# A change to a kernel

A Trainium2 kernel in Tile. Each change is traced through the code before it is run; then its result is given, and at the end why.

## The inputs

From the reference program:

~~~python
D_MODEL = 1024
BATCH = 1
SEQ = 1024
DEPTH = 1
MEM_LEN = 256
N_MIXERS = 4
GROUP_WIDTH = D_MODEL // N_MIXERS
DIL_HEADS = 4
DIL_HEAD_DIM = GROUP_WIDTH // DIL_HEADS
DIL_BRANCHES = ((128, 1), (512, 4), (2048, 16))
ATTN_BLOCK = 128
RET_HEADS = 4
RET_DK = GROUP_WIDTH // RET_HEADS
RET_DV = GROUP_WIDTH // RET_HEADS
RET_CHUNK = 128
GLA_HEADS = 4
GLA_DV = GROUP_WIDTH // GLA_HEADS
GLA_DK = GLA_DV // 2
GLA_GATE_RANK = 16
GLA_TAU = 16.0
GLA_CHUNK = 64
S5_CH = 16
S5_GROUPS = GROUP_WIDTH // S5_CH
S5_STATE = 64
S5_DT_MIN = 1e-3
S5_DT_MAX = 1e-1
MEM_HEADS = 4
MEM_HEAD_DIM = D_MODEL // MEM_HEADS
D_FF = (8 * D_MODEL + 767) // 768 * 256
DEEPNORM_ALPHA = (2 * DEPTH) ** 0.25
DEEPNORM_BETA = (8 * DEPTH) ** -0.25
LN_EPS = 1e-5
NEG_INF = -1e30
D_IN = sum(IN_SIZES)
kernel_name = 'hybrid_dilated_ret_gla_s5_block'
_first_inputs = setup_inputs
_narrow_inputs = setup_inputs
~~~

The reference program's inputs, by name, type and shape:

~~~text
x: float32 [1, 1024, 1024]
mem: float32 [1, 256, 1024]
w_in: float32 [1, 1024, 2832]
ret_gn_g: float32 [1, 256]
gla_w_gate: float32 [1, 16, 128]
gla_b_gate: float32 [1, 128]
gla_gn_g: float32 [1, 256]
s5_a_re: float32 [1, 16, 64]
s5_a_im: float32 [1, 16, 64]
s5_log_dt: float32 [1, 16]
s5_b_re: float32 [1, 16, 64, 16]
s5_b_im: float32 [1, 16, 64, 16]
s5_c_re: float32 [1, 16, 16, 64]
s5_c_im: float32 [1, 16, 16, 64]
s5_d: float32 [1, 16, 16]
s5_w_glu: float32 [1, 256, 256]
s5_b_glu: float32 [1, 256]
w_mix_out: float32 [1, 1024, 1024]
ln_mix_g: float32 [1, 1024]
ln_mix_b: float32 [1, 1024]
w_mem_q: float32 [1, 1024, 1024]
w_mem_kv: float32 [1, 1024, 2048]
w_mem_o: float32 [1, 1024, 1024]
ln_mem_g: float32 [1, 1024]
ln_mem_b: float32 [1, 1024]
w_ff_gate: float32 [1, 1024, 2816]
w_ff_up: float32 [1, 1024, 2816]
w_ff_down: float32 [1, 2816, 1024]
ln_ff_g: float32 [1, 1024]
ln_ff_b: float32 [1, 1024]
~~~

## The kernel

This version passes the check below. Parts that the changes do not touch are left out, as marked.

~~~python
import math
from contextlib import ExitStack
import numpy as np
import concourse.bass as bass
import concourse.tile as tile
from concourse import mybir
F32 = mybir.dt.float32
F32R = mybir.dt.float32r
I32 = mybir.dt.int32
U8 = mybir.dt.uint8
BF16 = mybir.dt.bfloat16
AF = mybir.ActivationFunctionType
# ... lines 13 to 17 left out
D = 1024
KC = D // P
DFF = 2816
NFF = DFF // P
ALPHA = 2.0 ** 0.25
EPS = 1e-5
WCH = 1024
C4 = 37
NPAIR = NFF // 2
NST = NPAIR - 2
NFIRST = 3
# ... lines 29 to 31 left out
class Kernel:
    def __init__(self, ctx, tc, a):
        self.tc, self.nc, self.a, self.es = tc, tc.nc, a, ctx
        self.c4 = ctx.enter_context(tc.tile_pool(name="c4", bufs=C4))
        self.cst = ctx.enter_context(tc.tile_pool(name="cst", bufs=1))
        self.sp = ctx.enter_context(tc.tile_pool(name="sp", bufs=4))
        self.wp = ctx.enter_context(tc.tile_pool(name="wp", bufs=1))
        self.psx = ctx.enter_context(ExitStack())
        self.ps = self.psx.enter_context(tc.tile_pool(name="ps", bufs=2, space=PSUM))
        dr = ctx.enter_context(tc.tile_pool(name="ydr", bufs=1, space=bass.MemoryType.DRAM))
# ... lines 42 to 45 left out
        self.hdr = [{q: dt(f"h{q}{i}", 512) for q in (HV if i < NST else HC)} for i in range(NPAIR)]
        self.tdr = [{q: dt(f"t{q}{i}", 512) for q in ("T1", "T2", "T3", "T4")} for i in range(NST)]
# ... lines 48 to 72 left out
    def next_w(self, ahead=3):
        while self.wq and len(self.wi) <= ahead:
            self.wi.append(self.loadw(*self.wq.pop(0)))
        return self.wi.pop(0)
    def item(self, name, gen, srcs):
        self.items.append((name, gen, srcs))
# ... lines 79 to 90 left out
    def weave(self, mixer, limit, rate=1.0):
        at = {it[0]: i for i, it in enumerate(self.items)}
# ... lines 93 to 113 left out
    def big(self, s, dt=F32):
        t = self.c4.tile([P, 1024], dt, tag="c4", name=self.nm(s))
        i = self.nc.gpsimd.memset(t[:, 0:2].bitcast(F32), 0.0)
        if self.touch is not None:
            self.order(i, self.touch)
        self.touch = i
        return t
# ... lines 121 to 124 left out
    def split(self, hi, lo, src):
        return (self.nc.scalar.copy(out=hi, in_=src),
                self.nc.vector.tensor_tensor(out=lo, in0=src, in1=hi.bitcast(F32), op=ALU.subtract))
    def split_all(self, parts):
        for hi, lo, src in parts:
            self.nc.scalar.copy(out=hi, in_=src)
        for hi, lo, src in parts:
            self.last = self.nc.vector.tensor_tensor(out=lo, in0=src, in1=hi.bitcast(F32), op=ALU.subtract)
    def loadw(self, src, n=1024):
        raw = self.wp.tile([P, WCH], F32, tag="wraw", name=self.nm("wraw"), bufs=3)
        load = self.nc.sync.dma_start(raw[:, :n], src)
        hi = self.wp.tile([P, WCH], F32R, tag="whi", name=self.nm("whi"), bufs=4)
        lo = self.wp.tile([P, WCH], F32R, tag="wlo", name=self.nm("wlo"), bufs=4)
        self.last_load = (load, *self.split(hi[:, :n], lo[:, :n], raw[:, :n]))
# ... lines 139 to 207 left out
    def last_norm(self, tt, g, b, out):
# ... lines 209 to 218 left out
        nc.vector.tensor_scalar(out=t, in0=m, scalar1=c, scalar2=None, op0=ALU.subtract)
# ... lines 220 to 244 left out
    def new_xT(self, s, ks=range(4)):
        return [{k: self.big(s, F32R) for k in ks} for _ in range(2)]
# ... lines 247 to 249 left out
    def mem_load(self):
        m = [[], []]
        for i in range(2):
            raw = self.wp.tile([P, WCH], F32, tag="wraw", name=self.nm("wraw"), bufs=3)
            self.gate(self.nc.sync.dma_start(raw[:, :1024], self.a["memT"][i]), self.last)
            hi, lo = self.big("memh", F32R), self.big("meml", F32R)
            self.split(hi, lo, raw[:, :1024])
            m[0].append(hi)
            m[1].append(lo)
        self.memT = m
    def fill_kv(self):
        m = self.memT
        mem = lambda k: [m[i][k // 4][:, (k % 4) * 256:(k % 4) * 256 + 256] for i in range(2)]
        self.KT = [[self.big("KT", F32R) for _ in range(2)] for _ in range(2)]
# ... lines 264 to 272 left out
        self.V = [[self.big("V", F32R) for _ in range(2)] for _ in range(2)]
        for cg in range(2):
            w = [self.next_w() for _ in range(4)]
# ... lines 276 to 284 left out
    def load_y(self, k):
        raw = self.big("yraw")
        self.gate(self.nc.sync.dma_start(raw, self.ydr[k]), self.late)
        return raw
    def mix_pre(self, hf, anchor):
        raw = [self.big("yraw") for _ in range(2)]
        for k in range(4, 8):
            self.gate(self.nc.sync.dma_start(raw[k // 2 - 2][:, (k % 2) * 512:(k % 2) * 512 + 512],
                                             self.ydr[k][:, hf * 512:(hf + 1) * 512]), anchor)
        self.yT.append(self.new_xT("yT", (2, 3)))
        for k in range(2):
            self.split(self.yT[hf][0][2 + k], self.yT[hf][1][2 + k], raw[k])
# ... lines 297 to 312 left out
    def fill_mixcd(self):
        self.X = []
        for tt in range(NT):
            self.X.append(self.big("X"))
            self.gate(self.nc.sync.dma_start(self.X[tt], self.a["x"][tt]), self.last)
        for c in range(2):
            w = [self.next_w() for _ in range(2)]
            for tt in range(NT):
                yield from self.mix_part(tt, c, w, range(4, 8), ALPHA, False)
    def fill_mixab(self):
        g, b = self.bcast_row("ln_mix_g"), self.bcast_row("ln_mix_b")
        w = [self.next_w() for _ in range(4)]
        self.x1T = [None, None]
        self.mark = None
        for tt in range(NT):
            if tt % 4 == 0:
                hf = tt // 4
                self.yT[hf] = [{**d, **e} for d, e in zip(self.yT[hf], self.new_xT("yT", (0, 1)))]
# ... lines 331 to 345 left out
    def fill_q(self, hf, h):
        xT = self.x1T[hf]
        q = self.t[f"q{hf}{h}"] = [self.big("q", F32R) for _ in range(2)]
# ... lines 349 to 357 left out
    def mem_scores(self, q, h):
        nc = self.nc
        pp = [self.bank("s").rearrange("p (t m) -> p t m", t=2) for _ in range(2)]
# ... lines 361 to 378 left out
    def mem_turn(self, pm):
        pT = [self.big("pT", F32R) for _ in range(2)]
        ps = [self.tr("pt") for _ in range(2)]
# ... lines 382 to 388 left out
    def mem_pv(self, pT, h):
        o = [self.big("oT", F32R) for _ in range(2)]
        ps = self.two("pv")
        ps = [ps[:, :512], ps[:, 512:]]
        for dt in range(2):
            for mt in range(2):
                c = h * 256 + dt * P
                self.mm3(ps[dt], [self.V[i][mt][:, c:c + P] for i in range(2)],
                         [x[:, mt * 512:(mt + 1) * 512] for x in pT], mt == 0, mt == 1)
        self.split_all([[x[:, dt * 512:(dt + 1) * 512] for x in o] + [ps[dt]] for dt in range(2)])
        return o
    def mem_heads(self, hf):
        pm, o = {}, []
        if hf:
            yield "o0"
        yield f"q{hf}0"
        yield f"q{hf}1"
        def scores(h):
            pm[h] = self.mem_scores(self.t.pop(f"q{hf}{h}"), h)
        scores(0)
        yield 6.0
        pT = self.mem_turn(pm.pop(0))
        yield 2.2
        o.append(self.mem_pv(pT, 0))
        yield f"q{hf}2"
        scores(1)
        yield 6.2
        pT = self.mem_turn(pm.pop(1))
        scores(2)
        yield 0.5
        o.append(self.mem_pv(pT, 1))
        yield 2.5
        pT = self.mem_turn(pm.pop(2))
        yield f"q{hf}3"
        o.append(self.mem_pv(pT, 2))
        self.xt_new(1 - hf)
        t0 = 0 if hf else 4
        self.xt(t0)
        oT = self.t[f"o{hf}"] = [[x[i] for x in o] for i in range(2)]
        w, ps = [self.next_w() for _ in range(4)], self.two("wo")
        self.o_part(ps, oT, w, 0, range(2))
        scores(3)
        self.o_part(ps, oT, w, 0, range(2, 6))
        self.o_part(ps, oT, w, 1, range(3))
        pT = self.mem_turn(pm.pop(3))
        self.o_part(ps, oT, w, 1, range(3, 6))
        o.append(self.mem_pv(pT, 3))
        for i in range(2):
            oT[i].append(o[3][i])
        self.ow = w, ps
        self.xt(t0 + 1)
    def xt_new(self, hf):
        if hf:
            self.x1T[1] = self.new_xT("xT")
        else:
            self.xr, self.xv = {}, {}
    def xt(self, t):
        if self.xr is None:
            self.transpose_x(self.X[t], self.x1T[t // 4], t)
        else:
            self.x2_turn(t)
    def x2_turn(self, t):
        th, c0 = t // 4, (t % 4) * P
        for kh in range(2):
            if t % 4 == 0:
                self.xr[kh, th] = [self.big("xr") for _ in range(2)]
            ps = self.tr("xt")
            for k in range(4):
                kk = 4 * kh + k
                self.tp(ps[:, k, :], self.X[t][:, kk * P:(kk + 1) * P])
            for kp in range(2):
                (self.nc.scalar.copy if t >= 6 else self.copy)(self.xr[kh, th][kp].rearrange("p (k t) -> p k t", k=2)[:, :, c0:c0 + P],
                                                                ps[:, 2 * kp:2 * kp + 2, :])
            if t == 3:
                self.x2_version(f"B{kh + 1}1", self.xr[kh, 0])
    def x2_version(self, name, src):
        v = self.xv[name] = [[self.big("xv", F32R) for _ in range(2)] for _ in range(2)]
        for kp in range(2):
            self.split(v[0][kp], v[1][kp], src[kp])
    def x2_sums(self):
        tt = lambda e, o, a, b, op: [e.tensor_tensor(out=o[i], in0=a[i], in1=b[i], op=op) for i in range(2)]
        v, g = self.nc.vector, self.nc.gpsimd
        b11, b12, b21, b22 = [self.xr[q] for q in ((0, 0), (0, 1), (1, 0), (1, 1))]
        tt(v, b11, b12, b11, ALU.subtract)
        self.x2_version("T1", b11)
        tt(v, b11, b22, b11, ALU.subtract)
        self.x2_version("T2", b11)
        self.qu = [self.big(n) for n in ("gq", "gu2")]
        tt(g, b12, b22, b12, ALU.subtract)
        self.x2_version("B22", b22)
        tt(g, b21, b21, b11, ALU.subtract)
        self.x2_version("T3", b12)
        self.x2_version("T4", b21)
        self.xr = None
    def o_part(self, ps, oT, w, t, ks):
        for k in ks:
            lhs = [oT[i][k // 2][:, (k % 2) * 512 + t * P:(k % 2) * 512 + t * P + P] for i in range(2)]
            r = [x[:, (k % 2) * 512:(k % 2) * 512 + 512] for x in w[k // 2]]
            self.mm3(ps[:, t * 512:(t + 1) * 512], lhs, r, k == 0, k == KC - 1)
    def fill_o(self, hf):
        oT = self.t[f"o{hf}"]
        if hf == 0:
            self.lnm = self.bcast_row("ln_mem_g"), self.bcast_row("ln_mem_b")
        w, pair = self.ow
        for c in range(2):
            if c:
                w = [self.next_w() for _ in range(4)]
            for t in range(4) if c else (2, 0, 3):
                tt = 4 * hf + t
                if t == 0 and not c:
                    for i in range(2):
                        self.o_part(pair, oT, w, i, range(6, KC))
                    for i in range(2):
                        self.residual(self.X[tt + i], slice(0, 512), 0, pair[:, i * 512:(i + 1) * 512], ALPHA)
                    yield 2.6
                    self.xt(2 if hf else 6)
                    yield 0.9
                    continue
                ps = self.bank("wo")
                for k in range(KC):
                    lhs = [oT[i][k // 2][:, (k % 2) * 512 + t * P:(k % 2) * 512 + t * P + P] for i in range(2)]
                    r = [x[:, (k % 2) * 512:(k % 2) * 512 + 512] for x in w[k // 2]]
                    self.mm3(ps, lhs, r, k == 0, k == KC - 1)
                    if k == KC - 1:
                        self.residual(self.X[tt], slice(c * 512, (c + 1) * 512), c, ps, ALPHA)
                        if c:
                            self.layer_norm(self.X[tt], *self.lnm, 2)
                            self.nc.sync.dma_start(self.xdr[tt], self.X[tt])
                    yield 0.65
                if not c and t == 3:
                    self.xt(3 if hf else 7)
                    yield 0.9
                if c and hf and t >= 2:
                    self.xt(tt - 2)
                    yield 0.9
    def memory(self):
        a = self.a
        self.xr = None
        wo = [a["w_o"][c, p] for c in range(2) for p in range(4)]
        self.items, self.fi = [], 0
        for hf in range(2):
            if hf:
                self.item("o0", self.fill_o(0), wo)
            for h in range(4):
                self.item(f"q{hf}{h}", self.fill_q(hf, h), [a["w_q"][2 * h + f] for f in range(2)])
        self.item("o1", self.fill_o(1), wo)
        self.weave(self.mem_heads(0), "q03")
        self.weave(self.mem_heads(1), "q13")
        while self.fill(len(self.items) - 1) is not None:
# ... lines 538 to 544 stand in the diff
        for n, o, x, y in (("T1", b11, b12, b11), ("T3", b12, b22, b12), ("T2", b22, b22, b11), ("T4", b21, b21, b22)):
            nc.gpsimd.tensor_tensor(out=o, in0=x, in1=y, op=ALU.subtract)
            nc.sync.dma_start(self.tdr[i][n], o)
    def versions(self, *raws):
        hi = self.wp.tile([P, WCH], F32R, tag="whi", name=self.nm("whi"), bufs=4)
        lo = self.wp.tile([P, WCH], F32R, tag="wlo", name=self.nm("wlo"), bufs=4)
        for c, raw in zip((0, 512), raws) if len(raws) > 1 else ((0, raws[0]),):
            n = raw.shape[-1]
            self.split(hi[:, c:c + n], lo[:, c:c + n], raw)
        return hi, lo
    def gu_stream(self):
        nc, g = self.nc, self.nc.gpsimd
        wt = lambda: self.wp.tile([P, WCH], F32, tag="wraw", name=self.nm("wraw"), bufs=3)
        def load(t, i, q):
            nc.sync.dma_start(t, self.a["w_gu"][i, q])
            return t
        def sub(o, x, y, op=ALU.subtract):
            g.tensor_tensor(out=o, in0=x, in1=y, op=op)
# ... lines 563 to 583 stand in the diff
    def more_v(self, n):
        while len(self.vi) < n:
            v = next(self.vs, None)
            if v is None:
                break
            self.vi.append(v)
    def next_v(self, ahead=2):
        self.more_v(ahead + 1)
        return self.vi.pop(0)
    def gu_prod(self, ps, name, start):
        w, x = self.next_v(), self.xv[name]
        for m in range(2):
            for k in range(4):
                c = m * 512 + k * P
# ... lines 598 to 605 stand in the diff
        if mid:
            mid()
        for m in self.gu_prod(c, "B21", False):
            if m:
                nc.vector.tensor_tensor(out=h, in0=h, in1=c[1], op=ALU.mult)
            else:
                nc.scalar.activation(out=h, in_=c[0], func=AF.Silu)
        return e1, h
# ... lines 614 to 620 stand in the diff
            tt(v, H(t, m), src[m], H(t, m))
            if m == 0:
                nc.scalar.activation(out=H(t, 0), in_=H(t, 0), func=AF.Silu)
            else:
                tt(v, H(t, 0), H(t, 0), H(t, 1), ALU.mult)
        for m in self.gu_prod(b, "T1", True):
            tt(v, H(q, m), b[m], H(e1, m))
        for m in self.gu_prod(a, "T2", True):
            tt(v, H(u, m), a[m], H(e1, m))
        for m in self.gu_prod(b, "B22", False):
            finish(u, m, b)
        for m in self.gu_prod(a, "T3", False):
            finish(q, m, a)
        a11, a21, a22, a12 = h, H(u, 0), H(q, 0), H(e1, 0)
        d = self.hdr[i]
        st = lambda n, t: nc.sync.dma_start(d[n], t)
        st("A11", a11)
        st("A22", a22)
        if i < NST:
            s1, s2, s3, s4 = H(q, 1), self.half("s2"), H(u, 1), H(e1, 1)
            tt(g, s1, a21, a22)
            st("S1", s1)
            tt(g, s2, s1, a11, ALU.subtract)
            st("S2", s2)
            tt(g, s3, a11, a21, ALU.subtract)
            st("S3", s3)
        else:
            st("A21", a21)
        for m in self.gu_prod(a, "T4", False):
            finish(e1, m, a)
        st("A12", a12)
        if i < NST:
            tt(g, s4, a12, s2, ALU.subtract)
            st("S4", s4)
    def down_stream(self):
        nc = self.nc
        wd = self.a["w_down"]
        for an, bn in self.DOWN:
            for i in range(NST):
                r = self.wp.tile([P, WCH], F32, tag="wraw", name=self.nm("wraw"), bufs=3)
                nc.sync.dma_start(r[:, :512], self.hdr[i][an])
                b = self.tdr[i][bn] if bn[0] == "T" else wd[i + (bn[1] == "2") * NPAIR][
                    :, (bn[2] == "2") * 512:(bn[2] == "2") * 512 + 512]
                nc.sync.dma_start(r[:, 512:], b)
                yield self.versions(r)
# ... lines 666 to 689 stand in the diff
            self.X.append(self.big("X"))
            nc.sync.dma_start(self.X[t], self.xdr[t])
        g, b = self.bcast_row("ln_ff_g"), self.bcast_row("ln_ff_b")
        self.vs = self.down_stream()
        hs = [slice(0, 512), slice(512, 1024)]
        def product(ps, start, evict):
            for i in range(NST):
                w = self.next_v()
                for j in range(4):
                    self.mm3(ps[j], [q[:, j * P:(j + 1) * P] for q in w], [q[:, 512:] for q in w],
                             start and i == 0, i == NST - 1, skip_group_check=True)
                    if i == NST - 1:
                        x, sl, scale = evict(j)
                        nc.vector.scalar_tensor_tensor(out=x[:, sl], in0=x[:, sl], scalar=scale, in1=ps[j],
                                                       op0=ALU.mult, op1=ALU.add)
        L = []
        def last(i, f, q):
            hv, wv = [[self.big("dv", F32R) for _ in range(2)] for _ in range(2)]
            raw = [self.big("dr") for _ in range(2)]
            for t in range(2):
                nc.sync.dma_start(raw[0][:, hs[t]], self.hdr[i][f"A{t + 1}{q}"])
            nc.sync.dma_start(raw[1], self.a["w_down"][f])
            self.split(*hv, raw[0])
            self.split(*wv, raw[1])
            L.append((hv, wv))
        X = self.X
        r = [self.bank("dr") for _ in range(4)]
        product(r, True, lambda j: (X[4 + j], hs[1], ALPHA))
        ac = [self.bank("da") for _ in range(4)]
        product(ac, True, lambda j: (X[j], hs[0], ALPHA))
        last(NST, NST, 1)
        product(ac, False, lambda j: (X[j], hs[1], ALPHA))
        last(NST, NST + NPAIR, 2)
        product(r, False, lambda j: (X[j], hs[1], 1.0))
        last(NST + 1, NST + 1, 1)
        product(ac, False, lambda j: (X[4 + j], hs[1], 1.0))
        last(NST + 1, NST + 1 + NPAIR, 2)
        product(ac, False, lambda j: (X[4 + j], hs[0], ALPHA))
        r = [self.bank("dr") for _ in range(4)]
        product(r, True, lambda j: (X[j], hs[0], 1.0))
        for tt in range(NT):
            for nh in range(2):
                ps = self.bank("dn")
                for i, (hv, wv) in enumerate(L):
                    self.mm3(ps, [x[:, tt * P:(tt + 1) * P] for x in hv], [x[:, hs[nh]] for x in wv],
                             i == 0, i == len(L) - 1)
                self.residual(X[tt], hs[nh], nh, ps, 1.0)
            self.last_norm(tt, g, b, out)
    def load_xk(self, k, eng):
        nc = self.nc
        raw = self.big("xraw")
        self.xh[k], self.xl[k] = self.big("xh", F32R), self.big("xl", F32R)
        for hf in range(2):
            sl = slice(hf * 512, (hf + 1) * 512)
            i = (eng.dma_start(raw[:, sl], self.a["xT"][k][:, sl]), nc.scalar.copy(out=self.xh[k][:, sl], in_=raw[:, sl]),
                 (nc.vector if k < 2 else nc.gpsimd).tensor_tensor(
                     out=self.xl[k][:, sl], in0=raw[:, sl], in1=self.xh[k][:, sl].bitcast(F32), op=ALU.subtract))
            if k < 2:
                self.chain(i)
                if hf == 0:
                    self.w0.append(self.next_w(0))
                    self.chain(self.last_load)
    def chain(self, ins):
        if self.prev is not None:
            for i, e in zip(ins, self.prev):
                self.order(i, e)
        self.prev = ins
    def xm(self, k, sl):
        return [self.xh[k][:, sl], self.xl[k][:, sl]]
    def proj_first(self):
        self.xh, self.xl = [None] * KC, [None] * KC
        self.prev, self.w0 = None, []
        self.pinned = True
        acc = [self.two("p0"), self.two("p0"), [self.bank("p0"), self.bank("p0")]]
        acc = [[a[:, :512], a[:, 512:]] for a in acc[:2]] + acc[2:]
        warm = self.tr("warm").rearrange("p a b -> p (a b)")
        for _ in range(4):
            self.mm(warm[:, :256], self.zero[:, :P], self.zero[:, :256], start=True, stop=True)
        w0 = self.a["w_p0"]
        self.wq += [(w0[0][:, :384], 384), (w0[0][:, 384:], 384)] + [(w0[kp], 768) for kp in range(1, 4)]
# ... lines 770 to 788 left out
        for f in range(2):
# ... lines 790 to 793 left out
            self.su.append(t)
            self.nc.sync.dma_start(self.sur[f][:, 3 * P:], t)
        t = self.big("gq")
# ... lines 797 to 799 left out
    def ev_q(self, name):
        t = [None, None]
        self.t[name] = t
        def evac(hf, ps):
            if hf == 0:
                t[:] = [self.big("q", F32R) for _ in range(2)]
# ... lines 806 to 840 left out
    def fill_v(self, name, n):
        c = 4 if n == 256 else 3
        w = [self.next_w() for _ in range(-(-KC // c))]
        out = []
        for tt in range(NT):
            if tt % 4 == 0:
                out.append(self.big(name))
# ... lines 848 to 867 left out
    def dilated(self, f):
# ... lines 869 to 872 left out
        for h in range(2):
            z = self.big("Z")
            nc.sync.dma_start(z, self.a["dil_bias"][2 * f + h])
            Z.append(z)
        pb, tb = [self.big("dp") for _ in range(2)], [self.big("dpT") for _ in range(3)]
# ... lines 878 to 968 left out
    def head_norm(self, x, v, scale=None):
# ... lines 970 to 972 left out
        g4 = lambda q: q.rearrange("p (t h) -> p t h", h=4)
        s4 = lambda q: q.unsqueeze(1).to_broadcast([P, 4, 4])
        if scale is not None:
            nc.vector.tensor_tensor(out=g4(v), in0=g4(v), in1=s4(scale[1]), op=ALU.mult)
        nc.vector.tensor_scalar(out=v, in0=v, scalar1=1.0 / 64, scalar2=EPS, op0=ALU.mult, op1=ALU.add)
        rs = self.rsqrt(v, 16, "hn")
        if scale is not None:
            nc.vector.tensor_tensor(out=g4(rs), in0=g4(rs), in1=s4(scale[0]), op=ALU.mult)
# ... lines 981 to 991 left out
    def retention(self):
# ... lines 993 to 1000 left out
        kdt = [self.big("kdt") for _ in range(2)]
# ... lines 1002 to 1012 left out
        for tt in range(NT - 1):
# ... lines 1014 to 1021 left out
        for tt in range(NT - 1):
# ... lines 1023 to 1033 left out
        y = [self.big("yb") for _ in range(2)]
# ... lines 1035 to 1066 left out
        for tt in range(NT):
# ... lines 1068 to 1082 left out
    def gla(self):
# ... lines 1084 to 1086 left out
        q = self.big("gq")
# ... lines 1088 to 1097 left out
        for i in range(2):
# ... lines 1099 to 1106 left out
            anchor = nc.vector.tensor_tensor(out=la[:, sl], in0=la[:, sl], in1=z, op=ALU.subtract)
# ... lines 1108 to 1112 left out
        qi, ke, kd = [self.big("qi") for _ in range(2)], None, la
# ... lines 1114 to 1127 left out
        nc.vector.tensor_tensor(out=la.rearrange("p (c n) -> p c n", n=64), in0=bl.to_broadcast([P, 16, 64]),
                                in1=b3, op=ALU.subtract)
# ... lines 1130 to 1159 left out
        y = [self.big("yc") for _ in range(2)]
# ... lines 1161 to 1163 left out
        def scores(tt):
            sl = slice(tt * P, (tt + 1) * P)
            s = self.two("gs").rearrange("p (a n) -> p a n", a=2)
# ... lines 1167 to 1193 left out
        for tt in range(NT):
# ... lines 1195 to 1207 left out
    def exp_precise(self, x, n, s):
# ... lines 1209 to 1215 left out
        v.tensor_scalar(out=k, in0=k, scalar1=M, scalar2=None, op0=ALU.subtract)
# ... lines 1217 to 1226 left out
    def sincos(self, ph, m, fh, fl, sn, cs, anchor=None):
# ... lines 1228 to 1231 left out
        v.tensor_scalar(out=sn, in0=ph, scalar1=M, scalar2=M, op0=ALU.add, op1=ALU.subtract)
        v.tensor_tensor(out=ph, in0=ph, in1=sn, op=ALU.subtract)
        v.tensor_tensor(out=sn, in0=fl, in1=m, op=ALU.mult)
        v.tensor_tensor(out=ph, in0=ph, in1=sn, op=ALU.add)
        v.tensor_scalar(out=sn, in0=ph, scalar1=M, scalar2=M, op0=ALU.add, op1=ALU.subtract)
        v.tensor_tensor(out=ph, in0=ph, in1=sn, op=ALU.subtract)
# ... lines 1238 to 1240 left out
    def s5_setup(self):
# ... lines 1242 to 1250 left out
        are, aim, dt = self.s5a[:, 0:8], self.s5a[:, 8:16], t("dt", 8)
# ... lines 1252 to 1257 left out
        v.tensor_scalar(out=k, in0=k, scalar1=M, scalar2=None, op0=ALU.subtract)
# ... lines 1259 to 1266 left out
        v.tensor_scalar(out=fh, in0=fh, scalar1=3072.0, scalar2=None, op0=ALU.subtract)
        v.tensor_tensor(out=fl, in0=f, in1=fh, op=ALU.subtract)
# ... lines 1269 to 1295 left out
        v.tensor_tensor(out=fi, in0=fi, in1=x, op=ALU.subtract)
# ... lines 1297 to 1303 left out
        v.tensor_tensor(out=bb[0], in0=bb[0], in1=y, op=ALU.subtract)
# ... lines 1305 to 1317 left out
    def s5_powers(self, src, t0, j0, neg, s, eng):
# ... lines 1319 to 1322 left out
        for i in range(2):
# ... lines 1324 to 1332 left out
            for g in range(2):
                r = slice(64 * g, 64 * g + 64)
                o = w4[r, :, :, 16 * g:16 * g + 16]
                if i == 0:
                    v.tensor_tensor(out=o, in0=a4[r], in1=b4[r], op=ALU.subtract)
                elif neg:
                    v.scalar_tensor_tensor(out=o, in0=a4[r], scalar=-1.0, in1=b4[r], op0=ALU.mult, op1=ALU.subtract)
                else:
                    v.tensor_tensor(out=o, in0=a4[r], in1=b4[r], op=ALU.add)
            out.append(w)
        return out
    def s5_tables(self, h):
# ... lines 1345 to 1349 left out
        for i in range(2):
# ... lines 1351 to 1358 left out
            Vw.append(o)
# ... lines 1360 to 1371 left out
        self.s5t.append((Vw, K.rearrange("p (b a c) -> p a b c", a=4, b=2), Cp))
# ... lines 1373 to 1386 left out
    def s5_scan(self, h, Vw, D, rot):
# ... lines 1388 to 1397 left out
        z, zz, s, xs = [self.big("s5z") for _ in range(4)]
        zr, zi, ta, tb = r3(z[:, :512]), r3(z[:, 512:]), r3(zz[:, :512]), r3(zz[:, 512:])
        tt = lambda o, a, b, op: v.tensor_tensor(out=o, in0=a, in1=b, op=op)
# ... lines 1401 to 1411 left out
        tt(zi, zi, tb, ALU.subtract)
# ... lines 1413 to 1420 left out
        tt(xr[:, :, hi], ta[:, :, lo], tb[:, :, lo], ALU.subtract)
# ... lines 1422 to 1438 left out
        tt = lambda o, a, b, op: v.tensor_tensor(out=o, in0=a, in1=b, op=op)
# ... lines 1440 to 1455 left out
    def s5_glu(self, D):
        nc, v, g2 = self.nc, self.nc.vector, self.su
        y = D[0:2]
        for f in range(2):
            gq = D[2 + f]
            v.tensor_scalar(out=gq, in0=g2[f], scalar1=0.25, scalar2=None, op0=ALU.mult)
# ... lines 1462 to 1466 left out
            for tq in range(2):
# ... lines 1468 to 1470 left out
                v.scalar_tensor_tensor(out=y[f].rearrange("p (c t) -> p t c", t=8)[:, 4 * tq:4 * tq + 4, :],
                                       in0=th.rearrange("p (t c) -> p t c", c=P), scalar=1.0,
                                       in1=gq[:, sl].rearrange("p (t c) -> p t c", c=P), op0=ALU.add, op1=ALU.mult)
        self.spill(6, y)
    def s5_start(self):
        nc = self.nc
        W = [self.s5_powers(self.s5["bb"], 0, 4 * h, False, [self.big("s5W") for _ in range(2)], nc.vector)
             for h in range(2)]
        C = [self.s5_powers(self.s5["c"], 8, 4 * h, True, [self.big("s5C") for _ in range(2)], nc.gpsimd)
             for h in range(2)]
        self.s5w, self.s5t = list(zip(W, C)), []
        self.s5r = self.s5_rot(0)
        self.s5D = [self.big("s5D") for _ in range(4)]
        self.s5d3 = [d.rearrange("p (s c) -> p s c", c=P) for d in self.s5D]
    def s5_run(self):
        D = self.s5d3
# ... lines 1487 to 1538 left out
    def spill(self, k, y):
        for i, t in enumerate(y):
# ... lines 1541 to 1600 left out
def host(i):
# ... lines 1602 to 1619 left out
    f["w_gu"] = np.stack([np.stack([np.concatenate([chunks_k(w, t * P, P, range(4 * q, 4 * q + 4)) for w in gu], axis=1)
                                    for t in (p, p + NPAIR) for q in range(2)]) for p in range(NPAIR)])
    f["w_down"] = np.asarray(i["w_ff_down"])[0].reshape(NFF, P, D)
# ... lines 1623 to 1627 left out
    o = dict(dq=0, dk=256, dv=512, rq=768, rk=1024, rv=1280, rg=1536, gq=1792, gk=1920, gv=2048, glow=2304,
             gog=2320, su=2576)
    o["su0"], o["su1"] = o["su"], o["su"] + P
    w0 = np.concatenate([w[:, o[n]:o[n] + P] for n in ("su0", "su1", "gq")], axis=1)
# ... lines 1632 to 1641 left out
    are, aim, ldt, br, bi, cr, ci = [np.asarray(i["s5_" + n])[0] for n in
                                     ("a_re", "a_im", "log_dt", "b_re", "b_im", "c_re", "c_im")]
# ... lines 1644 to 1662 left out
~~~

## The check

Each version is built for the chip and then run in the instruction-level simulator with its race detector on. The run must end, and the outputs must be finite and agree with the reference within bounds. A version can fail by a data race, a semaphore race, a deadlock, NaN or inf, wrong values, a read of memory that it has not written, or a refusal by the build. The simulator fills memory that was never written with NaN and refuses most reads of bytes that still belong to an earlier tile. Tile gives a tile its slot at its first write; tiles of one tag take their slots in the order in which the code first writes them, while other ready work may be reordered; a deadlock over slots is found when the kernel is built.

## Change 1, to the kernel above

~~~diff
--- before.py
+++ after.py
@@ -538,7 +538,7 @@
             pass
     def down_sums(self, i):
         nc = self.nc
-        raw = [self.big("dw") for _ in range(2)]
+        raw = self.dw
         for r, f in zip(raw, (i, i + NPAIR)):
             nc.sync.dma_start(r, self.a["w_down"][f])
         (b11, b12), (b21, b22) = [(q[:, :512], q[:, 512:]) for q in raw]
@@ -563,21 +563,22 @@
         for i in range(NFIRST):
             for q in range(2):
                 yield self.versions(load(wt(), i, q))
+        r21, r22, s1 = self.g3
         for i in range(NPAIR):
             r11 = load(wt(), i, 0)
             if i >= NFIRST:
                 yield self.versions(r11)
             r12 = load(wt(), i, 1)
-            t = self.g0 if i == 0 else [self.big(n) for n in ("gr", "gr", "gs", "gs")]
-            r21, r22, s1, s2 = load(t[0], i, 2), load(t[1], i, 3), t[2], t[3]
+            load(r21, i, 2)
+            load(r22, i, 3)
             sub(s1, r21, r22, ALU.add)
             if i >= NFIRST:
                 yield self.versions(r12)
-            sub(s2, s1, r11)
             yield self.versions(s1)
+            sub(s1, s1, r11)
             sub(r21, r11, r21)
-            sub(r12, r12, s2)
-            yield self.versions(s2)
+            yield self.versions(s1)
+            sub(r12, r12, s1)
             yield self.versions(r12)
             yield self.versions(r21)
             yield self.versions(r22)
@@ -598,8 +599,8 @@
                 self.mm3(ps[m], [q[:, c:c + P] for q in w], [q[k // 2][:, (k % 2) * 512:(k % 2) * 512 + 512] for q in x],
                          start and k == 0, k == 3, skip_group_check=True)
             yield m
-    def gu_first(self, i, e1=None, mid=None):
-        nc, e1 = self.nc, e1 or self.big("ge")
+    def gu_first(self, i, mid=None):
+        nc, e1 = self.nc, self.dw[0] if i == 2 else self.ge[i % 2]
         c, h = [self.bank("gc") for _ in range(2)], self.half("h")
         for m in self.gu_prod(c, "B11", True):
             nc.scalar.copy(out=e1[:, m * 512:m * 512 + 512], in_=c[m])
@@ -614,7 +615,7 @@
     def gu_rest(self, i, e1, h):
         nc, v, g = self.nc, self.nc.vector, self.nc.gpsimd
         a, b = [[self.bank(q) for _ in range(2)] for q in ("ga", "gb")]
-        q, u = self.qu if i == 0 else [self.big(n) for n in ("gq", "gu2")]
+        q, u = self.qu
         H = lambda t, m: t[:, m * 512:m * 512 + 512]
         tt = lambda e, o, x, y, op=ALU.add: e.tensor_tensor(out=o, in0=x, in1=y, op=op)
         def finish(t, m, src):
@@ -666,24 +667,25 @@
     DOWN = [("S1", "T1"), ("A11", "B11"), ("S2", "T2"), ("S4", "B22"), ("S3", "T3"), ("A22", "T4"), ("A12", "B21")]
     def ffn(self, out):
         nc = self.nc
+        self.g3 = [self.big(n) for n in ("gr", "gr", "gs")]
         self.vi, self.vs = [], self.gu_stream()
         self.psx.close()
         self.ps = self.psx.enter_context(self.tc.tile_pool(name="pf", bufs=8, space=PSUM, reuse_waits="tile"))
         self.bank = lambda s: self.ps.tile([P, 512], F32, tag="b", name=self.nm(s))
         self.tr = lambda s: self.bank(s).rearrange("p (a b) -> p a b", a=4)
-        e = [self.big("ge") for _ in range(NFIRST)]
-        f = [self.gu_first(0, e[0])]
+        self.ge, self.dw = [[self.big(n) for _ in range(2)] for n in ("ge", "dw")]
+        f = [self.gu_first(0)]
         self.xt(6)
         def mid():
             self.xt(7)
-            self.g0 = [self.big(n) for n in ("gr", "gr", "gs", "gs")]
             self.x2_sums()
-        f.append(self.gu_first(1, e[1], mid))
-        f.append(self.gu_first(2, e[2]))
+        f.append(self.gu_first(1, mid))
+        f.append(self.gu_first(2))
         for i in range(NPAIR):
-            if i >= 2:
-                self.down_sums(i - 2)
+            if i >= NFIRST:
+                self.down_sums(i - NFIRST)
             self.gu_rest(i, *(f[i] if i < NFIRST else self.gu_first(i)))
+        self.down_sums(NST - 1)
         self.xv = None
         self.X = []
         for t in range(NT):
~~~

### Trace

1. The hunks in order:
- `down_sums`: two fresh `big("dw")` tiles become the shared pair `self.dw` (tag c4).
- `gu_stream`: four tiles per trip (`gr, gr, gs, gs`, with `self.g0` at i = 0) become the three kept tiles `self.g3`. `s2` goes away, and `s1` is rewritten in place.
- `gu_first`: `e1` is `self.dw[0]` at i == 2, else `self.ge[i % 2]`.
- `gu_rest`: `q, u` are always `self.qu`.
- `ffn`: allocates g3 (3), ge (2) and dw (2) first, drops `self.g0` from `mid`, delays `down_sums` from i - 2 to i - NFIRST, and adds a final `down_sums(NST - 1)`.

2. Arithmetic of the stream. Old: s1 = r21 + r22, s2 = s1 - r11, r12 = r12 - s2, r21 = r11 - r21. New: `yield self.versions(s1)`, then `sub(s1, s1, r11)`, `sub(r21, r11, r21)`, `yield self.versions(s1)`, `sub(r12, r12, s1)`. The second yielded s1 equals the old s2, and r12 has already been yielded raw for i >= 3. The order of the yields is unchanged: s1, s2, r12, r21, r22, which meets T1, T2, B22, T3, T4 in `gu_rest`. The in-place write of `s1` follows its split in program order, so the tracked WAR dependency covers it. All operands are SBUF on gpsimd, which is legal. The values hold.

3. Trip counts. NPAIR = 11, NST = 9. The loop calls `down_sums(i - 3)` for i = 3..10, that is 0..7, and the added line gives 8. All nine `tdr` entries are stored before `down_stream` reads them. Closed.

4. Reuse of e1. i = 0 uses ge[0], 1 uses ge[1], 2 uses dw[0], 3 uses ge[1], 4 uses ge[0], 10 uses ge[0]. `gu_first(3)` comes after `gu_rest(1)`. dw[0] as e1 of pair 2 is last used in `gu_rest(2)`, and the first `down_sums(0)` comes at i = 3, before `gu_rest(3)`. No value is overwritten early in program order, and `self.ge` and `self.dw` are assigned before `gu_first(0)`. `self.g3` is set before the generator's first `next`. `self.qu` is set in `x2_sums`, which runs inside `mid` before any `gu_rest`. Closed.

5. Slots of tag c4: `bufs=C4`, 37. Every `big` does a memset at once (its first write, so it takes its slot there), and `self.order(i, self.touch)` ties it to the previous `big`'s memset. A tile is released only after all its accessors. Which tiles live to the end of the gate and up phase?
- g3: 3 (read by trip 10 of the stream).
- ge: 2 (pairs 9 and 10).
- dw: 2 (`down_sums(8)`).
- qu: 2 (`gu_rest(10)`).
- xv: B11, B21, T1, T2, B22, T3, T4, each `[[self.big("xv", F32R) for _ in range(2)] for _ in range(2)]`, so 4 tiles each, 28 in all. `gu_prod` reads `self.xv[name]` without popping, on every pair.

The sum is 3 + 2 + 2 + 2 + 28 = 37. The steady state fits exactly. Does the transition into it fit as well?

6. Walk `x2_sums`. `xr` holds 2 tiles for each of four keys, 8 in all. On entry, after `xt(7)`, the occupants that matter are xr 8, B11 and B21 8, g3 + ge + dw 7: 23.
- T1: +4, 27. b11 is written again and stays live.
- T2: +4, 31.
- qu: +2, 33.
- B22: +4, 37. In program order it fits only if everything else, such as X, is gone. After its split b22 has no reader left (b22 - b12 is issued just before), so 2 slots free. `tt(g, b21, b21, b11, ...)` is the last read of b11, so 2 more free: 33.
- T3: +4, 37. Its split is the last read of b12, so 2 free: 35.
- T4: needs 3 slots before its first split, which writes `v[0][0]` and `v[1][0]`, the first and third of the four tiles from the list comprehension. Two are free.

7. Could something release two more? The occupants at that point are B11, B21, T1, T2, B22, T3 (24), g3 3, ge 2, dw 2, qu 2 and b21 2, which is 35. The third T4 tile would be number 38.
- b21: its last reader is the T4 split itself, `self.split(v[0][kp], v[1][kp], src[kp])`, which writes v[1][0], the very third tile that has no slot. A cycle.
- g3: held until trip 10 of the stream.
- ge, dw, qu: held until pair 10 or `down_sums(8)`.
- xv: held until pair 10.

Can running ahead of program order reach trip 10? The stream's output goes through whi/wlo with `bufs=4`. The versions of r22 of pair 0 are consumed by `self.gu_prod(a, "T4", False)`, which reads the T4 tiles. Later versions can fill at most the other slots of that tag, so the stream cannot come near trip 10 before T4 exists. The `finish(e1, m, a)` of pair 0 also depends on T4, and ge[0], qu and the like are rewritten by later pairs only after it. No release is reachable.

8. Does the same count condemn the passing code, making it a miscount? There, at T4, the occupants are 24 xv, b21 2, qu 2, e 3 and g0 4 = 35, and T4's four would make 39 in total. But `self.g0` belonged to trip 0 alone. Its `s1` is last read by the T1 versions and the subtraction, and its `s2` by `versions(s2)` and `sub(r12, r12, s2)`. These feed the T1 and T2 products, whose xv tiles already exist, and no other `big` stands between. Ready work may be reordered ahead of the waiting memsets, so both `gs` slots free, giving the third and fourth T4 tile. The count is thus consistent with a pass, and the change removes this early release: its single `s1` stays live over all eleven trips, and the four shared pairs stay held past T4 as well.

9. `half`, whose body is left out: before the change 37 c4 tiles plus several live halves (three `h`) would be held at `gu_rest(0)`, so it appears to use another tag. If it did use c4, demand would only grow. The shortage does not depend on it.

10. Remaining places. PSUM tags are unaltered. `down_sums` in place on dw is ordered by tracked dependencies, and the stores to DRAM before the next load into dw are tracked too. After the phase, xv, dw, g3 and ge all die, so the 8 X tiles find room. Nothing else fails.

11. Weighing: values, indices and operand legality close. The finding in steps 6 and 7 does not depend on the schedule: T4's third tile, which the first split writes, would be number 38 with b21 alive, against 37, and every holder waits on T4. Slot waits that can never be met are found at the build as a deadlock. The forecast is a deadlock over c4 slots in `x2_version("T4", b21)`.

Verdict before the run: it deadlocks (chance of passing: 5 in 100).

### Result

The version deadlocked.

~~~text
DeadlockException: Deadlock detected!
Tile xv1143_7839 (needed by I-7840, InstMemset from kernel.py::116) is waiting for a slot of tag 'c4' of pool 'c4' (bufs=37); all of that tag's slots are held by dw1096_7629, dw1097_7631, ge1094_7625, ge1095_7627, gq1131_7803, gr1091_7615, gr1092_7617, gs1093_7619, gu21132_7805, xr1004_7099, xr1005_7101, xv1043_7354, xv1044_7356, xv1045_7358, xv1046_7360, xv1048_7373, xv1049_7375, xv1050_7377, xv1051_7379, xv1123_7777, xv1124_7779, xv1125_7781, xv1126_7783, xv1127_7791, xv1128_7793, xv1129_7795, xv1130_7797, xv1133_7809, xv1134_7811, xv1135_7813, xv1136_7815, xv1137_7823, xv1138_7825, xv1139_7 [cut]
Tile whi1180_8168 (needed by I-8170, InstTensorCopy from kernel.py::126) is waiting for a slot of tag 'whi' of pool 'wp' (bufs=4); all of that tag's slots are held by whi1165_8016, whi1169_8055, whi1172_8098, whi1178_8138.
Tile wraw1205_8455 (needed by I-8456, InstDMACopy from kernel.py::559) is waiting for a slot of tag 'wraw' of pool 'wp' (bufs=3); all of that tag's slots are held by wraw1184_8230, wraw1185_8232, wraw1201_8412.
If the tiles on a line above must be live at the same time, raise bufs= for their tag or give some of them another tag.
  line 1661, in kernel: with tile.TileContext(nc, schedule_with_timeline_sim=True) as tc, ExitStack() as ctx:
~~~

## Trying a fix

Steps 6 and 7 found this fault. The waiting xv1143_7839 is the third T4 tile, the "number 38" of step 7. The message's visible holders include dw1096 and dw1097, gr, gr and gs, both ge, both qu and b21's xr1004 and xr1005; its xv list is cut. The whi and wraw lines likely follow from that wait.

~~~diff
--- before.py
+++ after.py
@@ -674,5 +674,5 @@
         self.bank = lambda s: self.ps.tile([P, 512], F32, tag="b", name=self.nm(s))
         self.tr = lambda s: self.bank(s).rearrange("p (a b) -> p a b", a=4)
-        self.ge, self.dw = [[self.big(n) for _ in range(2)] for n in ("ge", "dw")]
+        self.ge = [self.big("ge") for _ in range(2)]
         f = [self.gu_first(0)]
         self.xt(6)
@@ -681,4 +681,5 @@
             self.x2_sums()
         f.append(self.gu_first(1, mid))
+        self.dw = [self.big("dw") for _ in range(2)]
         f.append(self.gu_first(2))
         for i in range(NPAIR):
~~~

At T4 the older holders are 24 xv, g3 3, ge 2, qu 2 and b21 2, which is 33, so its four tiles end at 37. T4's splits then free b21's two slots for dw, before pair 2 first uses dw[0]. Pairs 0 and 1 never read self.dw. The steady state stays at exactly 37, with no slack, so the main risks are a c4 tile in a left-out body or a second fault hidden by the deadlock. Chance of passing: 88 in 100.

The patched version passed the check.

The pass confirms that taking the `dw` tiles after `x2_sums` removes the deadlock, and that no second fault was hidden behind it for the check; the patched version was not run on a chip. The patch cures the fault. The shared buffers all stay. It gives up early `dw` slots, so pair 2's first write to `dw[0]` now waits for slots to free, and with `bufs=C4` nothing is spare.

## Why change 1 failed

The rule is the slot rule of the check: a tile takes its slot at its first write, tiles of one tag are first written in code order, and a slot returns only after the last use of its tile. When every holder is needed by work that waits for the new tile, the build finds a deadlock. In the passing kernel `self.g0` served trip 0 alone, so its two `gs` tiles could free first.

On a chip. The build stops while the instructions are being ordered, so no program exists and nothing reaches a chip.

The trace in hindsight. Steps 5 to 7 decided it, and they hold: the steady state fits exactly, and T4 does not fit with b21 alive.

Step 9 rested on the left-out body of `half`. The patched version holds all 37 slots in the steady state while later pairs still need an `h`, so its pass bears out that `half` uses another tag. Step 8's account of how `gs` freed in the passing code remains inference from the printed stream. The closures of steps 2 to 4 and 10 could not be tested while the build stopped. The patched version keeps those lines, apart from where `dw` is allocated, and its pass agrees with them.

To carry over. When per-trip tiles are made permanent to share a tag, count the peak while the long-lived set is still being built, sources included, not only the steady state. A set that fits exactly at the end can still deadlock when a last source is freed only by the copy that needs the new slots and the rest of the set already holds the others. The patched version has the same exact fit and the same last source, and it passes because `dw` is taken only after that copy.
